# A change to a kernel

A Trainium2 kernel in raw Bass for eight cores. Each change is traced through the code before it is run; then its result is given, and at the end why.

## The inputs

From the reference program:

~~~python
D_MODEL = 1024
BATCH = 4
SEQ = 8192
DEPTH = 2
CHUNK = 64
EXPAND = 2
E_A = EXPAND * D_MODEL // 2
E_B = EXPAND * D_MODEL // 2
A_GROUPS = 8
A_BLOCK = 128
B_GROUPS = 8
CONV_WIDTH = 31
PLE_DIM = 256
NORM_EPS = 1e-6
LN_EPS = 1e-5
N_IN = 3 * E_A + 3 * E_B + 2 * D_MODEL
SPLIT_IDX = [E_A, 2 * E_A, 3 * E_A, 3 * E_A + E_B, 3 * E_A + 2 * E_B,
             3 * E_A + 3 * E_B, 3 * E_A + 3 * E_B + D_MODEL]
def setup_inputs(seed: int = 0) -> dict:
    key = jax.random.key(seed)
    ks = jax.random.split(key, 20)
    f32 = jnp.float32
    nrm = lambda k, shape, scale: jax.random.normal(k, shape, f32) * scale
    return {
        "x": nrm(ks[0], (BATCH, SEQ, D_MODEL), 1.0),
        "p": nrm(ks[1], (DEPTH, BATCH, SEQ, PLE_DIM), 1.0),
        "norm_g": 1.0 + nrm(ks[2], (DEPTH, D_MODEL), 0.05),
        "w_in": nrm(ks[3], (DEPTH, D_MODEL, N_IN), D_MODEL ** -0.5),
        "b_in": nrm(ks[4], (DEPTH, N_IN), 0.02),
        "a_ln_g": 1.0 + nrm(ks[5], (DEPTH, E_A), 0.05),
        "a_ln_b": nrm(ks[6], (DEPTH, E_A), 0.02),
        "a_ws": nrm(ks[7], (DEPTH, A_GROUPS, A_BLOCK, A_BLOCK), A_BLOCK ** -0.5),
        "a_bs": 1.0 + nrm(ks[8], (DEPTH, A_GROUPS, A_BLOCK), 0.1),
        "b_conv_w": nrm(ks[9], (DEPTH, CONV_WIDTH, E_B), CONV_WIDTH ** -0.5),
        "b_conv_b": nrm(ks[10], (DEPTH, E_B), 0.02),
        "b_gn_g": 1.0 + nrm(ks[11], (DEPTH, E_B), 0.05),
        "b_gn_b": nrm(ks[12], (DEPTH, E_B), 0.02),
        "w_pa": nrm(ks[13], (DEPTH, E_A, D_MODEL), E_A ** -0.5),
        "w_pb": nrm(ks[14], (DEPTH, E_B, D_MODEL), E_B ** -0.5),
        "w_out": nrm(ks[15], (DEPTH, D_MODEL, D_MODEL), D_MODEL ** -0.5),
        "ple_norm_g": 1.0 + nrm(ks[16], (DEPTH, D_MODEL), 0.05),
        "w_ple_gate": nrm(ks[17], (DEPTH, D_MODEL, D_MODEL), D_MODEL ** -0.5),
        "w_ple": nrm(ks[18], (DEPTH, PLE_DIM, D_MODEL), PLE_DIM ** -0.5),
        "final_g": 1.0 + nrm(ks[19], (D_MODEL,), 0.05),
    }
~~~

## The kernel

This version passes the check below. Parts that the changes do not touch are left out, as marked.

~~~python
import numpy as np
from contextlib import ExitStack
import concourse.bass as bass
import concourse.mybir as mybir
from concourse.bass_utils import run_bass_kernel_spmd
F32 = mybir.dt.float32
BF16 = mybir.dt.bfloat16
AF = mybir.ActivationFunctionType
ALU = mybir.AluOpType
NCORES = 8
D = 1024
T = 512
PRE = 128
HW = 32
# ... lines 15 to 26 left out
BCH = {k: v // 128 for k, v in WIN_OFF.items()}
# ... lines 28 to 31 left out
C_CB = 176
C_GNG = 192
C_GNB = 208
C_PLEG = 224
# ... lines 36 to 41 stand in the diff
        self.uses = [0] * n
        self.among(range(n))
    def among(self, slots):
        self.slots, self.i = list(slots), 0
    def take(self):
        s = self.slots[self.i % len(self.slots)]
        self.i += 1
        self.uses[s] += 1
        return s, self.uses[s] - 1
class Norm:
    def __init__(self, idx, bk, src, nt, gcol, dst):
        self.idx, self.bk, self.src, self.nt, self.gcol, self.dst = idx, bk, src, nt, gcol, dst
class Halo:
    def __init__(self, l, n):
        self.l, self.n, self.mate = l, n, None
        self.bk = {}
# ... lines 58 to 60 left out
        self.bk = {}
        self.n1 = self.n2 = None
class Pass:
    def __init__(self, f, l, nt, tile, last):
        self.f, self.l, self.nt, self.tile, self.last = f, l, nt, tile, last
# ... lines 66 to 68 left out
        self.bk = {}
        self.w = {}
        self.prev = self.next = None
        self.n1 = self.n2 = self.nf = None
        self.mate = self.halo = self.halo_norm = None
class Plan:
    def __init__(self, ntile):
        self.banks = Ring(8)
# ... lines 77 to 84 left out
        self.passes = [Pass(f, l, T, t, t == ntile - 1) for f, (l, t) in enumerate(todo)]
# ... lines 86 to 95 left out
            stores += 1
            p.stores = stores
# ... lines 98 to 109 stand in the diff
        return n
    def norm1(self, p):
        p.n1 = self.norm(('x', p.xb), p.nt, C_NG + p.l * 8, ('Bh', p.xb))
    def final(self, p):
        p.nf = self.norm(('x', p.xb), p.nt, C_FG, ('x', p.xb))
    def group(self, p, name, c, *wkey):
        p.bk[name, c] = self.banks.take()
        if wkey:
            self.used(p.w[wkey], p.bk[name, c])
    def used(self, w, bk):
        w['last'] = bk
    def load(self, p, *key):
        s, use = self.slots.take()
        first = p.l == 0 and key[0] != 'cw' and key not in self.seen
        if first:
            self.seen.add(key)
            self.casts[s] += 1
        else:
            self.loads[s] += 1
        p.w[key] = dict(key=key, p=p, slot=s, use=use, first=first, at=16 * (self.casts if first else self.loads)[s],
                        last=None)
        self.wseq.append(p.w[key])
    def mated(self, p, name, hh, *wkey):
        if p.mate:
            p.mate.bk[name, hh] = self.banks.take()
            if wkey:
                self.used(p.w[wkey], p.mate.bk[name, hh])
    def half(self, p, name, hh):
        self.load(p, name, hh)
        for m in range(4):
            self.group(p, name, hh * 4 + m, name, hh)
        self.mated(p, name, hh, name, hh)
    def tail(self, p):
        for hh in range(2):
# ... lines 144 to 149 left out
    def layer(self, p):
        q = p.before
        p.vb0 = self.vblocks
        self.vblocks += p.nb
        self.half(p, 'u', 0)
# ... lines 155 to 160 stand in the diff
        elif p.mate:
            self.setup = [self.banks.take() for i in range(4)]
        self.half(p, 'za', 1)
        for hh in range(2):
            self.load(p, 'v', hh)
            for b in range(p.nb):
                self.group(p, 'v', (hh, b), 'v', hh)
            self.mated(p, 'v', hh, 'v', hh)
            if hh == 0 and q and q.l == 1:
                self.final(q)
# ... lines 171 to 176 stand in the diff
        for g in range(8):
            self.group(p, 'mix', g)
        self.mated(p, 'mix', 0)
        self.half(p, 'ab', 1)
        for hh in range(2):
# ... lines 182 to 186 left out
        if p.mate:
            self.banks.among([7])
            self.mated(p, 'cv', 0)
        for hh in range(2):
            self.load(p, 'cw', hh)
            self.banks.among(range(4))
# ... lines 193 to 219 stand in the diff
    nc = bass.Bass("TRN2", target_bir_lowering=False)
    TOK = T * ntile
    NTOKIN = PRE + TOK
    plan = Plan(ntile)
    passes = plan.passes
# ... lines 225 to 227 left out
    consts_d = nc.dram_tensor("consts", [128, NCOL], F32, kind="ExternalInput").ap()
# ... lines 229 to 239 left out
    def sb(name, shape, dt):
        return es.enter_context(nc.sbuf_tensor(name, shape, dt))
    def sem(name):
        return es.enter_context(nc.semaphore(name))
    xT = [sb("xT0", [128, 8, T], F32), sb("xT1", [128, 8, T], F32)]
    Bh = [sb("Bh0", [128, 8, T], BF16), sb("Bh1", [128, 8, T], BF16)]
    Bu = sb("Bu", [128, 8, T], BF16)
    Bv = sb("Bv", [128, 8, T], BF16)
    By = sb("By", [128, 8, T], BF16)
# ... lines 249 to 252 left out
    sdev = sb("sdev", [128, 4, T], F32)
    rstd = sb("rstd", [128, 2, T], F32)
    br = sb("br", [128, 8, T], BF16)
# ... lines 256 to 262 left out
    consts = sb("consts_sb", [128, NCOL], F32)
    wsTbf = sb("wsTbf", [128, 1024], BF16)
    Ct = sb("Ct", [128, 1024], F32)
    bv2 = sb("bv2", [128, 1024], BF16)
# ... lines 267 to 274 stand in the diff
    bst = sb("bst", [128, 4, 2, 6], F32)
    bmv = sb("bmv", [128, 4, 2], F32)
    bsd = sb("bsd", [128, 4, 2], F32)
# ... lines 278 to 280 left out
    banks = [es.enter_context(nc.psum_tensor("ps%d" % i, [128, 512], F32)) for i in range(8)]
    filled = [sem("filled%d" % i) for i in range(8)]
    done = [sem("done%d" % i) for i in range(8)]
# ... lines 284 to 291 left out
    pPload = sem("pPload")
    const_dma = sem("const_dma")
# ... lines 294 to 299 stand in the diff
    squares = sem("squares")
    lnexp = sem("lnexp")
# ... lines 302 to 330 left out
    m_merged = sem("m_merged")
    m_x = sem("m_x")
# ... lines 333 to 339 stand in the diff
    x_done = sem("x_done")
    stored = sem("stored")
    def ccol(base, l, k):
        c = base + l * 8 + k
        return consts[:, c:c + 1]
# ... lines 345 to 365 left out
    sqP = inside(512, 128, BF16)
# ... lines 367 to 370 left out
    sdevP = inside(2688, 256, F32)
# ... lines 372 to 375 left out
    pgP = sdev[:, 2, 0:256].rearrange("p (c t) -> p c t", c=8)
    sigh = sdev[:, 1, 0:256].rearrange("p (c t) -> p c t", c=8)
    ct1 = sdev[:].rearrange("p a t -> p (a t)")[:, 0:1024]
# ... lines 379 to 384 stand in the diff
    HALF_COPIES = 16 * 16
# ... lines 386 to 413 left out
    def wview(s, nk=8):
        if nk == 8:
            return wring[:, s, :].rearrange("p (k n) -> p k n", k=8)
        return wring[:, s, 0:2048].rearrange("p (k n) -> p k n", k=2)
    def wload_of(w):
        return (wcast if w['first'] else wload)[w['slot']]
    def tensor_program(h):
        def group(bk, wv, m, rhs, nt, nk=8):
            b, k = bk
            if k:
                h.wait_ge(done[b], k)
            for kc in range(nk):
                ins = h.matmul(banks[b][:, :nt], lhsT=wv[:, kc, m * 128:(m + 1) * 128], rhs=rhs[:, kc, :nt],
                               start=(kc == 0), stop=(kc == nk - 1))
            ins.then_inc(filled[b])
        def halfblock(p, name, hh, rhs, nt):
            w = p.w[name, hh]
            h.wait_ge(wload_of(w), w['at'])
            for m in range(4):
                group(p.bk[name, hh * 4 + m], wview(w['slot']), m, rhs, nt)
        def mate_half(name, hh, rhs):
# ... lines 435 to 439 left out
            for m in range(4):
                for kc in range(8):
                    ins = h.matmul(banks[b][:, m * n:(m + 1) * n], lhsT=wview(w['slot'])[:, kc, m * 128:(m + 1) * 128],
                                   rhs=rhs[:, kc, :], start=(kc == 0), stop=(kc == 7))
            ins.then_inc(filled[b])
        def halfblock_by_k(p, name, rhs, ready, base):
            w = p.w[name, 0]
            h.wait_ge(wload_of(w), w['at'])
# ... lines 448 to 452 left out
            for kc in range(8):
                h.wait_ge(ready, base + kc + 1)
                for m in range(4):
                    b, k = p.bk[name, m]
                    ins = h.matmul(banks[b][:, :p.nt], lhsT=wv[:, kc, m * 128:(m + 1) * 128],
# ... lines 458 to 472 stand in the diff
                l, hh = divmod(i, 2)
# ... lines 474 to 477 left out
        def values(p, hh):
            w = p.w['v', hh]
            h.wait_ge(wload_of(w), w['at'])
            wv = wview(w['slot'])
            for blk in range(p.nb):
# ... lines 483 to 485 left out
                rows = slice(32 * blk, 32 * blk + 32)
# ... lines 487 to 541 left out
        def mate_conv_half(w, hh):
# ... lines 543 to 546 left out
            for q in range(4):
                c = 4 * hh + q
                for j in range(8):
                    for g in range(4):
                        o = q * 1024 + j * 128 + g * 32
                        ins = h.matmul(banks[b][32 * g:32 * g + 32, c * HW:(c + 1) * HW],
                                       lhsT=wring[:, w['slot'], o:o + 32],
                                       rhs=hshP[:, c, g, HW - 4 * j:2 * HW - 4 * j], start=(c == 0 and j == 0), stop=(j == 7),
                                       tile_position=(0, 32 * g), skip_group_check=True)
            if hh == 1:
                ins.then_inc(filled[b])
        def mate_centre():
            b, k = mate.bk['cv', 0]
            h.wait_ge(m_cev, 1)
            h.matmul(banks[b][:, 0:8 * HW], lhsT=nj128_bf[:], rhs=brP.rearrange("p c t -> p (c t)"),
                     start=False, stop=True, skip_group_check=True).then_inc(m_centred)
        def mate_variance():
            b, k = mate.bk['var', 0]
# ... lines 565 to 585 stand in the diff
                if hh == 0:
                    halfblock_by_k(p, 'pg', Bh[p.xb], normed, 8 * p.n2.idx)
# ... lines 588 to 590 left out
                if p.mate:
                    h.wait_ge(normed, 8 * mate.n2.idx + 8)
                    mate_half('pg', hh, Bhh)
                h.wait_ge(wload_of(w), w['at'])
# ... lines 595 to 609 left out
        def first_layer(p):
# ... lines 611 to 634 left out
            mate_half('ga', 0, BhP[:, :, last])
            centre_half(p, 0)
            h.wait_ge(mix_done, 8 * p.f + 8)
# ... lines 638 to 646 stand in the diff
            centre_half(p, 1)
# ... lines 648 to 657 stand in the diff
            halfblock(p, 'pb', 1, By, p.nt)
            mate_half('pb', 1, yP)
            halfblock_by_k(p, 'out', Bu, merged, 8 * p.f)
# ... lines 661 to 667 left out
            norm(p.next.n1)
        def layer(p):
            q, hb = p.before, Bh[p.xb]
# ... lines 671 to 678 stand in the diff
            halfblock(p, 'za', 1, hb, p.nt)
            if q and q.l < p.l:
# ... lines 681 to 690 stand in the diff
            mix(p)
            halfblock(p, 'ab', 1, hb, p.nt)
            for hh in range(2):
                halfblock(p, 'zb', hh, hb, p.nt)
            if p.halo:
                h.wait_ge(normed, 8 * p.halo.n.idx + 8)
                for hh in range(2):
                    halfblock(p.halo, 'gt', hh, Bhh, HW)
# ... lines 699 to 717 stand in the diff
            halfblock(p, 'out', 1, Bu, p.nt)
        h.wait_ge(setup_dve, SETUP_SMALL)
        norm(passes[0].n1)
# ... lines 721 to 724 left out
        norm(p.n2)
        tail(p)
        norm(p.nf)
# ... lines 728 to 736 stand in the diff
                h.wait_ge(normed, 8 * (n.idx - 1))
            h.activation(out=rstd[:, r, :nt], in_=banks[b][:, :nt], func=AF.Ln, bias=eps[:, 0:1],
                         scale=1.0 / D).then_inc(done[b])
            h.wait_ge(done[b], k + 1)
            h.activation(out=rstd[:, r, :nt], in_=rstd[:, r, :nt], func=AF.Exp, scale=-0.5).then_inc(lnexp)
        def square(n, kc):
            h.activation(out=By[:, kc, :n.nt], in_=norm_in(n, kc), func=AF.Square).then_inc(squares)
# ... lines 744 to 759 left out
        def glu_half(p, hh):
            for m in range(4):
# ... lines 762 to 766 left out
                h.activation(out=sig[:, c, :p.nt], in_=banks[b][:, :p.nt], func=AF.Sigmoid,
                             bias=bcol(p.l, BCH['gt'] + c)).then_inc(done[b])
        def halo_half(o, hh):
            for c in range(4 * hh, 4 * hh + 4):
                b, k = o.bk['gt', c]
# ... lines 772 to 780 stand in the diff
                h.wait_ge(done[ba], ka + 1)
                h.activation(out=sig[:, c, :p.nt], in_=banks[b][:, :p.nt], func=AF.Tanh,
                             bias=half_bias(p.l, name, c), scale=0.5).then_inc(done[b])
        def conv_copy_half(p, hh):
            for c in range(4 * hh, 4 * hh + 4):
# ... lines 786 to 791 left out
                h.activation(out=br[:, c % 4, :p.nt], in_=banks[b][:, :p.nt], func=AF.Identity,
                             bias=ccol(C_CB, p.l, c)).then_inc(cev)
        def conv_square_half(p, hh):
            for c in range(4 * hh, 4 * hh + 4):
                b, k = p.bk['cv', c]
                h.wait_ge(centred, 8 * p.f + c + 1)
                h.activation(out=br[:, 4 + c % 4, :p.nt], in_=banks[b][:, :p.nt], func=AF.Square,
                             bias=ccol(C_CB, p.l, c)).then_inc(csq)
# ... lines 800 to 816 stand in the diff
        def mate_half(name, hh, out, func, bias=True):
# ... lines 818 to 820 left out
            for m in range(4):
                c = 4 * hh + m
                ins = h.activation(out=out[:, c, :], in_=banks[b][:, m * n:(m + 1) * n], func=func,
                                   **(dict(bias=bcol(0, BCH[name] + c)) if bias else {}))
            ins.then_inc(done[b])
# ... lines 826 to 840 left out
        def mate_conv_copy():
# ... lines 842 to 844 left out
            for c in range(8):
                ins = h.activation(out=brP[:, c, :], in_=banks[b][:, c * HW:(c + 1) * HW], func=AF.Identity,
                                   bias=ccol(C_CB, 0, c))
            ins.then_inc(m_cev)
        def mate_conv_square():
            b, k = mate.bk['cv', 0]
            h.wait_ge(m_centred, 1)
            for c in range(8):
                ins = h.activation(out=sqP[:, c * HW:(c + 1) * HW], in_=banks[b][:, c * HW:(c + 1) * HW],
                                   func=AF.Square, bias=ccol(C_CB, 0, c))
            ins.then_inc(m_csq)
# ... lines 856 to 862 stand in the diff
            b, k = mate.bk['cv', 0]
            h.wait_ge(done[b], k + 1)
            for c in range(8):
                ins = h.activation(out=brP[:, c, :], in_=sdevP[:, c * HW:(c + 1) * HW], func=AF.Silu,
                                   bias=ccol(C_GNB, 0, c), scale=ccol(C_GNG, 0, c))
            ins.then_inc(m_csilu)
        def u_half(p, hh):
            for c in range(4 * hh, 4 * hh + 4):
                b, k = p.bk['u', c]
                h.wait_ge(filled[b], k + 1)
                h.activation(out=Bu[:, c, :p.nt], in_=banks[b][:, :p.nt], func=AF.Gelu_apprx_tanh,
                             bias=bcol(p.l, BCH['u'] + c)).then_inc(done[b])
# ... lines 875 to 897 left out
        def v_half(p, hh):
            for blk in range(p.nb):
                b, k = p.bk['v', (hh, blk)]
                h.wait_ge(filled[b], k + 1)
                h.activation(out=gv[:, blk, hh * 512:(hh + 1) * 512], in_=banks[b][:, :],
                             func=AF.Gelu_apprx_tanh).then_inc(done[b])
# ... lines 904 to 916 left out
        def first_layer(p):
# ... lines 918 to 954 left out
            mate_gate_half('gb', 1)
            conv_silu_half(p, 1)
            mate_conv_silu()
# ... lines 958 to 976 stand in the diff
            za_half(p, 1)
            if q and q.nf:
                squares_result(q.nf, q)
            if p.halo_norm:
                h.wait_ge(m_x, 2)
                for kc in range(8):
# ... lines 983 to 992 stand in the diff
            zb_half(p, 0)
# ... lines 994 to 997 left out
            conv_copy_half(p, 0)
# ... lines 999 to 1035 stand in the diff
                h.scalar_tensor_tensor(
                    out=norm_out(n, kc), in0=norm_in(n, kc), scalar=consts[:, n.gcol + kc:n.gcol + kc + 1],
                    in1=rstd[:, r, :n.nt], op0=ALU.mult, op1=ALU.mult).then_inc(normed)
# ... lines 1039 to 1041 left out
        def glu_chunks(p, hh):
            for c in range(4 * hh, 4 * hh + 4):
# ... lines 1044 to 1047 left out
                h.scalar_tensor_tensor(
                    out=hglu[:, c, HW:HW + p.nt], in0=banks[b][:, :p.nt], scalar=bcol(p.l, BCH['ab'] + c),
                    in1=sig[:, c, :p.nt], op0=ALU.add, op1=ALU.mult).then_inc(done[b])
# ... lines 1051 to 1059 left out
        def head_copy(p, hh):
# ... lines 1061 to 1063 left out
            if p.mate:
                b, k = mate.bk['ab', hh]
                h.wait_ge(done[b], k + 1)
                h.tensor_scalar(out=hglu[:, cs, 0:HW], in0=hgluP[:, cs, HW:2 * HW],
                                scalar1=consts[:, C_FLAG:C_FLAG + 1], scalar2=None, op0=ALU.mult).then_inc(heads)
            elif p.tile == 0:
# ... lines 1070 to 1073 left out
                h.tensor_scalar(out=hglu[:, cs, 0:HW], in0=tails[:, p.l, cs, :],
                                scalar1=consts[:, C_FLAG:C_FLAG + 1], scalar2=None, op0=ALU.mult).then_inc(heads)
            else:
                h.wait_ge(tailed, p.tails_before)
                h.tensor_copy(out=hglu[:, cs, 0:HW], in_=tails[:, p.l, cs, :]).then_inc(heads)
        def tail_copy(p):
            for c in range(8):
                b, k = p.bk['ab', c]
# ... lines 1082 to 1099 stand in the diff
                h.tensor_tensor(out=By[:, c, :nt], in0=br[:, c % 4, :nt], in1=Bv[:, c, :nt],
                                op=ALU.mult).then_inc(cy)
        def gated_half(p, hh):
            nt = p.nt
            for c in range(4 * hh, 4 * hh + 4):
# ... lines 1105 to 1108 left out
                h.scalar_tensor_tensor(out=F16[:, c, :nt], in0=sig[:, c, :nt], scalar=1.0, in1=banks[b][:, :nt],
                                       op0=ALU.add, op1=ALU.mult).then_inc(done[b])
        def za_half(p, hh):
            for c in range(4 * hh, 4 * hh + 4):
                b, k = p.bk['za', c]
                h.wait_ge(done[b], k + 1)
                h.tensor_tensor(out=Bu[:, c, :p.nt], in0=Bu[:, c, :p.nt], in1=br[:, c % 4, :p.nt],
                                op=ALU.mult).then_inc(za_done)
        def v_statistics(p):
            for blk in range(p.nb):
                for a in range(2):
                    b, k = p.bk['v', (a, blk)]
                    h.wait_ge(done[b], k + 1)
# ... lines 1122 to 1127 stand in the diff
            h.scalar_tensor_tensor(out=bsd[:, 0:p.nb, 1], in0=bmv[:, 0:p.nb, 0], scalar=-1.0,
                                   in1=bsd[:, 0:p.nb, 0], op0=ALU.mult, op1=ALU.mult).then_inc(vscale)
# ... lines 1130 to 1208 left out
            h.tensor_tensor(out=FP[:, cs, :], in0=bank4(mate.bk['pa', hh]), in1=sigP[:, cs, 0:HW],
                            op=ALU.mult).then_inc(done[b])
# ... lines 1211 to 1238 left out
        def mate_ple_add(hh):
            cs = slice(4 * hh, 4 * hh + 4)
# ... lines 1241 to 1244 left out
            h.tensor_tensor(out=tmpP[:, cs, :], in0=bank4(mate.bk['ple', hh]), in1=pgP[:, cs, :],
                            op=ALU.mult).then_inc(done[b])
            h.wait_ge(done[b], k + 1)
            h.tensor_tensor(out=xP[:, cs, PRE - HW:PRE], in0=xP[:, cs, PRE - HW:PRE], in1=tmpP[:, cs, :],
                            op=ALU.add).then_inc(m_x)
        def first_layer(p):
            za_half(p, 0)
            mate_za(0)
            setup_sums()
# ... lines 1254 to 1259 stand in the diff
            for hh in range(2):
                if hh == 1:
                    mixed(p)
                    mate_mixed()
                glu_chunks(p, hh)
# ... lines 1265 to 1276 stand in the diff
            mate_conv_out()
            for hh in range(2):
# ... lines 1279 to 1287 left out
        def layer(p):
            q = p.before
            if q:
                norm(q.n2)
            za_half(p, 0)
            if q:
# ... lines 1294 to 1303 stand in the diff
                glu_half(p, hh)
            if not p.last:
                tail_copy(p)
# ... lines 1307 to 1318 stand in the diff
                merge_half(p, hh)
            for hh in range(2):
                out_half(p, hh)
        def merge_half(p, hh):
            nt = p.nt
            for c in range(4 * hh, 4 * hh + 4):
# ... lines 1325 to 1328 left out
                h.scalar_tensor_tensor(out=tmp[:, c % 2, :nt], in0=sig[:, c, :nt], scalar=1.0,
                                       in1=banks[b][:, :nt], op0=ALU.add, op1=ALU.mult).then_inc(done[b])
# ... lines 1331 to 1340 left out
        def build_conv(l):
            for hh in range(2):
                o = C_CW + 256 * l + 128 * hh
                h.tensor_tensor(
# ... lines 1345 to 1347 left out
                    op=ALU.mult).then_inc(cw_built)
        def setup_sums():
            for i, (b, k) in enumerate(plan.setup):
                l, hh = divmod(i, 2)
                h.wait_ge(filled[b], k + 1)
                for gg in range(4):
                    g = hh * 4 + gg
                    c = (ct1 if l else Ct)[:, g * 128:(g + 1) * 128]
                    ins = h.scalar_tensor_tensor(out=c, in0=banks[b][:, gg * 128:(gg + 1) * 128],
# ... lines 1357 to 1366 stand in the diff
        h.wait_ge(const_dma, 16)
        for l in range(NL):
            c = C_BIN + l * 64 + BCH['ga']
            h.tensor_scalar(out=halfb[:, 16 * l:16 * l + 16], in0=consts[:, c:c + 16], scalar1=0.5, scalar2=None,
                            op0=ALU.mult).then_inc(halved)
# ... lines 1372 to 1376 left out
        h.memset(wst3[64:128, :, 0:64], 0.0).then_inc(setup_dve)
        h.wait_ge(setup_dve, 9)
        h.tensor_copy(out=wsTbf[:], in_=wst_stage[:, 0:1024]).then_inc(setup_dve)
        h.tensor_copy(out=ws1, in_=wst_stage[:, 1024:2048]).then_inc(setup_dve)
# ... lines 1381 to 1476 left out
        first = passes[0]
# ... lines 1478 to 1590 left out
        base, hh = n[:-1], int(n[-1])
# ... lines 1592 to 1599 left out
def _consts(inp, flag):
    c = np.zeros((128, NCOL), np.float32)
    for l in range(2):
# ... lines 1603 to 1606 left out
        lags = np.zeros((32, 1024), np.float32)
        lags[:CW] = np.asarray(inp['b_conv_w'][l], np.float32)[::-1]
        lags = lags.reshape(8, 4, 8, 4, 32).transpose(1, 4, 2, 0, 3)
# ... lines 1610 to 1615 stand in the diff
    return np.ascontiguousarray(a.reshape(nt, -1, 128).transpose(2, 1, 0))
# ... lines 1617 to 1621 left out
def _make_in_maps(layers, xs, inp):
    B, S, _ = xs.shape
    half = S // 2
# ... lines 1625 to 1632 left out
    for core in range(2 * B):
# ... lines 1634 to 1649 left out
    half = S // 2
    out = np.empty((B, S, D), np.float32)
    for core in range(2 * B):
# ... lines 1653 to 1656 left out
def _run(layers, xs, inp):
    B, S, _ = xs.shape
# ... lines 1659 to 1666 left out
~~~

## The check

Each version is built for the chip and then run in the instruction-level simulator with its race detector on. The run must end, and the outputs must be finite and agree with the reference within bounds. A version can fail by a data race, a semaphore race, a deadlock, NaN or inf, wrong values, a read of memory that it has not written, or a refusal by the build. The simulator fills memory that was never written with NaN and refuses most reads of bytes that still belong to an earlier tile.

## Change 1, to the kernel above

~~~diff
--- before.py
+++ after.py
@@ -36,6 +36,7 @@
 C_FG = 240
 C_CW = 248
 C_FLAG = 760
+C_LOW = 761
 NCOL = 768
 class Ring:
     def __init__(self, n):
@@ -98,12 +99,25 @@
         self.stores = stores
         first = self.passes[0]
         self.norm1(first)
+        self.total(first.n1)
         first.mate = Mate()
         first.mate.n1 = self.norm(('xP', 0), PRE, C_NG, ('BhP', 0))
+        self.total(first.mate.n1)
         for p in self.passes:
             self.layer(p)
         self.tail(p)
         self.final(p)
+        self.total(p.nf)
+    def total(self, n):
+        n.tot = self.banks.take()
+    def chunks(self, p, name, hh, ms):
+        if 0 in ms:
+            self.load(p, name, hh)
+        for m in ms:
+            self.group(p, name, 4 * hh + m, name, hh)
+    def spread(self, p, cs):
+        for c in cs:
+            self.group(p, 'rep', c)
     def norm(self, src, nt, gcol, dst):
         n = Norm(self.norms, self.banks.take(), src, nt, gcol, dst)
         self.norms += 1
@@ -155,6 +169,8 @@
         if q:
             self.n2(q)
         self.half(p, 'u', 1)
+        if q:
+            self.total(q.n2)
         self.half(p, 'za', 0)
         if q:
             self.tail(q)
@@ -171,6 +187,10 @@
             if hh == 0 and p.prev and p.prev.mate:
                 self.halo_of_1 = Halo(1, self.norm(('xP', PRE - HW), HW, C_NG + 8, 'Bhh'))
                 p.halo_norm = p.next.halo = self.halo_of_1
+        if q and q.l == 1:
+            self.total(q.nf)
+        if p.halo_norm:
+            self.total(p.halo_norm.n)
         self.half(p, 'gt', 0)
         self.half(p, 'ab', 0)
         self.half(p, 'gt', 1)
@@ -193,27 +213,46 @@
             for c in range(4 * hh, 4 * hh + 4):
                 self.group(p, 'cv', c, 'cw', hh)
             self.banks.among(range(4, 7 if p.mate else 8))
-            for name in (('ga', 0), ('pa', 0), 'var', ('ga', 1)) if hh == 0 else (('pa', 1), ('gb', 0), 'var', ('gb', 1)):
-                if name == 'var':
-                    for c in range(4 * hh, 4 * hh + 4):
-                        self.group(p, 'var', c)
-                    if hh == 1:
-                        self.mated(p, 'var', 0)
-                    if hh == 0 and p.next and not p.mate:
-                        self.norm1(p.next)
-                else:
-                    self.half(p, *name)
+            first, second = (('ga', 'pa'), ('pa', 'gb'))[hh]
+            self.half(p, first, hh)
+            if p.mate:
+                self.half(p, second, 0)
+                self.group(p, 'var', hh)
+                if hh == 1:
+                    self.mated(p, 'var', 0)
+                self.half(p, ('ga', 'gb')[hh], 1)
+                self.spread(p, range(4 * hh, 4 * hh + 4))
+                continue
+            if hh == 0 and p.next:
+                self.norm1(p.next)
+            self.chunks(p, second, 0, (0, 1))
+            if hh == 0 and p.next:
+                self.total(p.next.n1)
+            if hh == 0:
+                self.chunks(p, second, 0, (2,))
+            self.group(p, 'var', hh)
+            self.chunks(p, second, 0, (3,) if hh == 0 else (2, 3))
+            third = ('ga', 'gb')[hh]
+            self.chunks(p, third, 1, (0,))
+            self.spread(p, (4 * hh, 4 * hh + 1))
+            self.chunks(p, third, 1, (1,))
+            self.spread(p, (4 * hh + 2, 4 * hh + 3))
+            self.chunks(p, third, 1, (2, 3))
         self.banks.among(range(8))
         for name in ('pb', 'out'):
             for hh in range(2):
                 self.half(p, name, hh)
         if p.mate:
             self.n2(p)
+            self.total(p.n2)
             p.mate.n2 = self.norm(('xP', PRE - HW), HW, C_PLEG, 'Bhh')
+            self.total(p.mate.n2)
             self.tail(p)
             self.norm1(p.next)
+            self.total(p.next.n1)
         elif not p.next:
             self.n2(p)
+            self.total(p.n2)
     def n2(self, p):
         p.n2 = self.norm(('x', p.xb), p.nt, C_PLEG + p.l * 8, ('Bh', p.xb))
 def build_program(ntile):
@@ -267,8 +306,8 @@
     Eb = sb("Eb", [128, 128], BF16)
     mask = sb("mask_sb", [128, 32], F32)
     halfb = sb("halfb", [128, 32], F32)
+    sixteenth = sb("sixteenth", [128, 128], BF16)
     ones_bf = sb("ones_bf", [128, 128], BF16)
-    j128_bf = sb("j128_bf", [128, 128], BF16)
     nj128_bf = sb("nj128_bf", [128, 128], BF16)
     eps = sb("eps", [128, 2], F32)
     dummy = sb("dmy_sb", [128, 2], F32)
@@ -294,6 +333,9 @@
     setup_dma = sem("setup_dma")
     setup_dve = sem("setup_dve")
     halved = sem("halved")
+    nhigh = sem("nhigh")
+    chigh = sem("chigh")
+    csplit = sem("csplit")
     bv_set = sem("bv_set")
     aside = sem("aside")
     swapped = sem("swapped")
@@ -333,7 +375,6 @@
     cev = sem("cev")
     centred = sem("centred")
     csq = sem("csq")
-    cexp = sem("cexp")
     csilu = sem("csilu")
     cy = sem("cy")
     merged = sem("merged")
@@ -379,6 +420,11 @@
     hsh_flat = hsh[:].rearrange("p a b t -> p (a b t)")
     cw_stage = [hsh_flat[:, 0:4096], hsh_flat[:, 4096:8192]]
     gv = F16[:].rearrange("p (b h) t -> p b (h t)", h=2)
+    nhi, nsplit = By[:, 0, :], By[:, 1, :]
+    vhi, vsplit = br[:, 4, :], br[:, 5, :]
+    vln = br[:, 6:8, :].rearrange("p a t -> p (a t)").bitcast(F32)
+    vrs = br[:, 2:4, :].rearrange("p a t -> p (a t)").bitcast(F32)
+    low = consts[:, C_LOW:C_LOW + 1]
     vhat = Bv[:].rearrange("p (b h) t -> p b (h t)", h=2)
     mate = passes[0].mate
     SETUP_DMA = 16 * 6
@@ -458,15 +504,27 @@
                                    rhs=rhs[:, kc, :p.nt], start=(kc == 0), stop=(kc == 7))
                     if kc == 7:
                         ins.then_inc(filled[b])
-        def norm(n):
+        def sums(n):
             b, k = n.bk
             if k:
                 h.wait_ge(done[b], k)
             for kc in range(8):
                 h.wait_ge(squares, 8 * n.idx + kc + 1)
-                ins = h.matmul(banks[b][:, :n.nt], lhsT=ones_bf[:], rhs=By[:, kc, :n.nt],
-                               start=(kc == 0), stop=(kc == 7))
+                g = kc % 4
+                ins = h.matmul(banks[b][32 * g:32 * g + 32, :n.nt], lhsT=ones_bf[:, 0:32], rhs=By[:, kc, :n.nt],
+                               start=(kc < 4), stop=(kc >= 4), tile_position=(0, 32 * g), skip_group_check=True)
             ins.then_inc(filled[b])
+        def total(n):
+            bs, ks = n.bk
+            h.wait_ge(done[bs], ks + 1)
+            b, k = n.tot
+            if k:
+                h.wait_ge(done[b], k)
+            h.matmul(banks[b][:, :n.nt], lhsT=sixteenth[:], rhs=nsplit[:, :n.nt], start=True,
+                     stop=True).then_inc(filled[b])
+        def norm(n):
+            sums(n)
+            total(n)
         def setup():
             h.wait_ge(setup_dve, SETUP_ALL)
             for i, (b, k) in enumerate(plan.setup):
@@ -565,21 +623,38 @@
             if k:
                 h.wait_ge(done[b], k)
             h.wait_ge(m_csq, 1)
-            h.matmul(banks[b][:, 0:8 * HW], lhsT=j128_bf[:], rhs=sqP, start=True, stop=True).then_inc(filled[b])
+            h.matmul(banks[b][:, 0:8 * HW], lhsT=nj128_bf[:], rhs=sqP, start=True, stop=True).then_inc(filled[b])
         def centre_half(p, hh):
             for c in range(4 * hh, 4 * hh + 4):
                 b, k = p.bk['cv', c]
                 h.wait_ge(cev, 8 * p.f + c + 1)
                 h.matmul(banks[b][:, :p.nt], lhsT=nj128_bf[:], rhs=br[:, c % 4, :p.nt], start=False, stop=True,
                          skip_group_check=True).then_inc(centred)
-        def variance_half(p, hh):
-            for c in range(4 * hh, 4 * hh + 4):
-                b, k = p.bk['var', c]
+        def variance(p, hh):
+            b, k = p.bk['var', hh]
+            if k:
+                h.wait_ge(done[b], k)
+            for m in range(4):
+                h.wait_ge(csq, 8 * p.f + 4 * hh + m + 1)
+                ins = h.matmul(banks[b][32 * m:32 * m + 32, :p.nt], lhsT=nj128_bf[:, 0:32], rhs=br[:, 4 + m, :p.nt],
+                               start=True, stop=True, tile_position=(0, 32 * m), skip_group_check=True)
+            ins.then_inc(filled[b])
+        def spread_chunks(p, cs):
+            for c in cs:
+                b, k = p.bk['rep', c]
                 if k:
                     h.wait_ge(done[b], k)
-                h.wait_ge(csq, 8 * p.f + c + 1)
-                h.matmul(banks[b][:, :p.nt], lhsT=j128_bf[:], rhs=br[:, 4 + c % 4, :p.nt],
-                         start=True, stop=True).then_inc(filled[b])
+            h.wait_ge(csplit, 2 * p.f + cs[0] // 4 + 1)
+            for c in cs:
+                b, k = p.bk['rep', c]
+                rows = slice(32 * (c % 4), 32 * (c % 4) + 32)
+                h.matmul(banks[b][:, :p.nt], lhsT=sixteenth[rows, :], rhs=vsplit[rows, :p.nt], start=True, stop=True,
+                         tile_position=(32 * (c % 4), 0), skip_group_check=True).then_inc(filled[b])
+        def chunks(p, name, hh, ms, rhs):
+            w = p.w[name, hh]
+            h.wait_ge(wload_of(w), w['at'])
+            for m in ms:
+                group(p.bk[name, hh * 4 + m], wview(w['slot']), m, rhs, p.nt)
         def tail(p):
             w = p.w['ple',]
             for hh in range(2):
@@ -638,9 +713,11 @@
             halfblock(p, 'pa', 0, Bu, p.nt)
             h.wait_ge(m_mix, 1)
             mate_half('pa', 0, uP)
-            variance_half(p, 0)
+            variance(p, 0)
             halfblock(p, 'ga', 1, hb, p.nt)
             mate_half('ga', 1, BhP[:, :, last])
+            for c in range(4):
+                spread_chunks(p, (c,))
             conv_half(p, 1)
             halfblock(p, 'pa', 1, Bu, p.nt)
             mate_half('pa', 1, uP)
@@ -648,10 +725,12 @@
             mate_centre()
             halfblock(p, 'gb', 0, hb, p.nt)
             mate_half('gb', 0, BhP[:, :, last])
-            variance_half(p, 1)
+            variance(p, 1)
             mate_variance()
             halfblock(p, 'gb', 1, hb, p.nt)
             mate_half('gb', 1, BhP[:, :, last])
+            for c in range(4, 8):
+                spread_chunks(p, (c,))
             halfblock_by_k(p, 'pb', By, cy, 8 * p.f)
             h.wait_ge(m_cy, 1)
             mate_half('pb', 0, yP)
@@ -671,8 +750,10 @@
             h.wait_ge(normed, 8 * p.n1.idx + 8)
             halfblock(p, 'u', 0, hb, p.nt)
             if q:
-                norm(q.n2)
+                sums(q.n2)
             halfblock(p, 'u', 1, hb, p.nt)
+            if q:
+                total(q.n2)
             halfblock(p, 'za', 0, hb, p.nt)
             if q:
                 tail(q)
@@ -681,10 +762,14 @@
                 h.wait_ge(swapped, 16 * 6)
             values(p, 0)
             if q and q.nf:
-                norm(q.nf)
+                sums(q.nf)
             if p.halo_norm:
-                norm(p.halo_norm.n)
+                sums(p.halo_norm.n)
             values(p, 1)
+            if q and q.nf:
+                total(q.nf)
+            if p.halo_norm:
+                total(p.halo_norm.n)
             halfblock(p, 'gt', 0, hb, p.nt)
             halfblock(p, 'ab', 0, hb, p.nt)
             halfblock(p, 'gt', 1, hb, p.nt)
@@ -699,19 +784,32 @@
                     halfblock(p.halo, 'ab', hh, Bhh, HW)
             conv_half(p, 0)
             halfblock(p, 'ga', 0, hb, p.nt)
+            if p.next:
+                sums(p.next.n1)
             centre_half(p, 0)
             h.wait_ge(mix_done, 8 * p.f + 8)
-            halfblock(p, 'pa', 0, Bu, p.nt)
-            variance_half(p, 0)
+            chunks(p, 'pa', 0, (0, 1), Bu)
             if p.next:
-                norm(p.next.n1)
-            halfblock(p, 'ga', 1, hb, p.nt)
+                total(p.next.n1)
+            chunks(p, 'pa', 0, (2,), Bu)
+            variance(p, 0)
+            chunks(p, 'pa', 0, (3,), Bu)
+            chunks(p, 'ga', 1, (0,), hb)
+            spread_chunks(p, (0, 1))
+            chunks(p, 'ga', 1, (1,), hb)
+            spread_chunks(p, (2, 3))
+            chunks(p, 'ga', 1, (2, 3), hb)
             conv_half(p, 1)
             halfblock(p, 'pa', 1, Bu, p.nt)
             centre_half(p, 1)
-            halfblock(p, 'gb', 0, hb, p.nt)
-            variance_half(p, 1)
-            halfblock(p, 'gb', 1, hb, p.nt)
+            chunks(p, 'gb', 0, (0, 1), hb)
+            variance(p, 1)
+            chunks(p, 'gb', 0, (2, 3), hb)
+            chunks(p, 'gb', 1, (0,), hb)
+            spread_chunks(p, (4, 5))
+            chunks(p, 'gb', 1, (1,), hb)
+            spread_chunks(p, (6, 7))
+            chunks(p, 'gb', 1, (2, 3), hb)
             halfblock_by_k(p, 'pb', By, cy, 8 * p.f)
             halfblock(p, 'pb', 1, By, p.nt)
             halfblock_by_k(p, 'out', Bu, merged, 8 * p.f)
@@ -728,9 +826,13 @@
     def scalar_program(h):
         def ln_table():
             h.activation(out=dummy[:, 1:2], in_=dummy[:, 0:1], func=AF.Ln)
+        def high(n):
+            b, k = n.bk
+            h.wait_ge(filled[b], k + 1)
+            h.activation(out=nhi[:, :n.nt], in_=banks[b][:, :n.nt], func=AF.Identity).then_inc(nhigh)
         def rsqrt(n):
             nt = n.nt
-            b, k = n.bk
+            b, k = n.tot
             r = n.idx % 2
             h.wait_ge(filled[b], k + 1)
             if n.idx >= 2:
@@ -772,9 +874,9 @@
                 h.wait_ge(filled[b], k + 1)
                 h.activation(out=sigh[:, c, :], in_=banks[b][:, :HW], func=AF.Sigmoid,
                              bias=bcol(o.l, BCH['gt'] + c)).then_inc(done[b])
-        def gate_half(p, name, hh):
+        def gate_half(p, name, hh, ms=None):
             prior = dict(ga='ab', gb='pa')[name]
-            for c in range(4 * hh, 4 * hh + 4):
+            for c in ms or range(4 * hh, 4 * hh + 4):
                 b, k = p.bk[name, c]
                 h.wait_ge(filled[b], k + 1)
                 ba, ka = p.bk[prior, c]
@@ -800,17 +902,16 @@
         def conv_rsqrt_half(p, hh):
             nt = p.nt
             ln_table()
-            for c in range(4 * hh, 4 * hh + 4):
-                b, k = p.bk['var', c]
-                h.wait_ge(filled[b], k + 1)
-                h.activation(out=sdev[:, c % 4, :nt], in_=banks[b][:, :nt], func=AF.Ln,
-                             bias=eps[:, 1:2]).then_inc(done[b])
-                h.wait_ge(done[b], k + 1)
-                h.activation(out=sdev[:, c % 4, :nt], in_=sdev[:, c % 4, :nt], func=AF.Exp,
-                             scale=-0.5).then_inc(cexp)
+            b, k = p.bk['var', hh]
+            h.wait_ge(filled[b], k + 1)
+            h.activation(out=vln[:, :nt], in_=banks[b][:, :nt], func=AF.Ln, bias=eps[:, 1:2],
+                         scale=-1.0).then_inc(done[b])
+            h.wait_ge(done[b], k + 1)
+            h.activation(out=vhi[:, :nt], in_=vln[:, :nt], func=AF.Exp, scale=-0.5).then_inc(chigh)
+            h.activation(out=vrs[:, :nt], in_=vln[:, :nt], func=AF.Exp, scale=-0.5).then_inc(chigh)
         def conv_silu_half(p, hh):
             for c in range(4 * hh, 4 * hh + 4):
-                b, k = p.bk['cv', c]
+                b, k = p.bk['rep', c]
                 h.wait_ge(done[b], k + 1)
                 h.activation(out=br[:, c % 4, :p.nt], in_=sdev[:, c % 4, :p.nt], func=AF.Silu,
                              bias=ccol(C_GNB, p.l, c), scale=ccol(C_GNG, p.l, c)).then_inc(csilu)
@@ -856,7 +957,8 @@
         def mate_conv_rsqrt():
             b, k = mate.bk['var', 0]
             h.wait_ge(filled[b], k + 1)
-            h.activation(out=sdevP, in_=banks[b][:, 0:8 * HW], func=AF.Ln, bias=eps[:, 1:2]).then_inc(done[b])
+            h.activation(out=sdevP, in_=banks[b][:, 0:8 * HW], func=AF.Ln, bias=eps[:, 1:2],
+                         scale=-1.0).then_inc(done[b])
             h.wait_ge(done[b], k + 1)
             h.activation(out=sdevP, in_=sdevP, func=AF.Exp, scale=-0.5).then_inc(m_cexp)
         def mate_conv_silu():
@@ -958,19 +1060,24 @@
             squares_out(p)
             b, k = mate.bk['out', 1]
             h.wait_ge(done[b], k + 1)
+            high(p.n2)
             rsqrt(p.n2)
             for kc in range(8):
                 square(mate.n2, kc)
+            high(mate.n2)
             rsqrt(mate.n2)
             ple_gates(p)
             squares_loaded(p.next)
+            high(p.next.n1)
             rsqrt(p.next.n1)
         def layer(p):
             q = p.before
             u_half(p, 0)
             if q:
+                high(q.n2)
+            u_half(p, 1)
+            if q:
                 rsqrt(q.n2)
-            u_half(p, 1)
             za_half(p, 0)
             if q:
                 ple_gates(q)
@@ -983,10 +1090,14 @@
                     square(p.halo_norm.n, kc)
             v_half(p, 0)
             if q and q.nf:
+                high(q.nf)
+            if p.halo_norm:
+                high(p.halo_norm.n)
+            v_half(p, 1)
+            if q and q.nf:
                 rsqrt(q.nf)
             if p.halo_norm:
                 rsqrt(p.halo_norm.n)
-            v_half(p, 1)
             glu_half(p, 0)
             v_normalize(p)
             glu_half(p, 1)
@@ -999,37 +1110,55 @@
             if p.next:
                 squares_loaded(p.next)
             gate_half(p, 'ga', 0)
+            if p.next:
+                high(p.next.n1)
             conv_square_half(p, 0)
-            conv_rsqrt_half(p, 0)
+            ln_table()
             if p.next:
                 rsqrt(p.next.n1)
-            gate_half(p, 'ga', 1)
+            conv_rsqrt_half(p, 0)
+            gate_half(p, 'ga', 1, (4, 5))
             conv_silu_half(p, 0)
+            gate_half(p, 'ga', 1, (6, 7))
             conv_copy_half(p, 1)
             conv_square_half(p, 1)
-            gate_half(p, 'gb', 0)
+            gate_half(p, 'gb', 0, (0, 1))
             conv_rsqrt_half(p, 1)
-            gate_half(p, 'gb', 1)
+            gate_half(p, 'gb', 0, (2, 3))
+            gate_half(p, 'gb', 1, (4, 5))
             conv_silu_half(p, 1)
+            gate_half(p, 'gb', 1, (6, 7))
             squares_out(p)
         h.wait_ge(setup_dve, SETUP_SMALL)
         squares_loaded(passes[0])
+        high(passes[0].n1)
         rsqrt(passes[0].n1)
         h.wait_ge(xPload, 16)
         for kc in range(8):
             square(mate.n1, kc)
+        high(mate.n1)
         rsqrt(mate.n1)
         h.wait_ge(const_dma, 16)
         h.wait_ge(halved, 2)
         first_layer(passes[0])
         for p in passes[1:]:
             layer(p)
+        high(p.n2)
         rsqrt(p.n2)
         ple_gates(p)
         squares_result(p.nf, p)
+        high(p.nf)
         rsqrt(p.nf)
     def vector_program(h):
+        def split(n):
+            b, k = n.bk
+            h.wait_ge(nhigh, n.idx + 1)
+            h.scalar_tensor_tensor(out=nsplit[:, :n.nt], in0=nhi[:, :n.nt], scalar=low, in1=banks[b][:, :n.nt],
+                                   op0=ALU.mult, op1=ALU.add).then_inc(done[b])
         def norm(n):
+            split(n)
+            scale(n)
+        def scale(n):
             r = n.idx % 2
             h.wait_ge(lnexp, n.idx + 1)
             for kc in range(8):
@@ -1082,18 +1211,28 @@
                 h.wait_ge(done[b], k + 1)
             h.wait_ge(heads, p.head + 2)
             h.tensor_copy(out=tails[:, p.l], in_=hglu[:, :, T:T + HW]).then_inc(tailed)
+        def centred_half(p, hh):
+            for c in range(4 * hh, 4 * hh + 4):
+                b, k = p.bk['cv', c]
+                h.wait_ge(centred, 8 * p.f + c + 1)
+                if 8 * p.f + c >= 4:
+                    h.wait_ge(csilu, 8 * p.f + c - 3)
+                h.tensor_scalar(out=sdev[:, c % 4, :p.nt], in0=banks[b][:, :p.nt], scalar1=ccol(C_CB, p.l, c),
+                                scalar2=None, op0=ALU.add).then_inc(done[b])
         def conv_half(p, hh):
             nt = p.nt
-            for c in range(4 * hh, 4 * hh + 4):
-                b, k = p.bk['cv', c]
-                h.wait_ge(cexp, 8 * p.f + c + 1)
-                h.scalar_tensor_tensor(
-                    out=sdev[:, c % 4, :nt], in0=banks[b][:, :nt], scalar=ccol(C_CB, p.l, c),
-                    in1=sdev[:, c % 4, :nt], op0=ALU.add, op1=ALU.mult).then_inc(done[b])
+            h.wait_ge(chigh, 2 * (2 * p.f + hh + 1))
+            h.scalar_tensor_tensor(out=vsplit[:, :nt], in0=vhi[:, :nt], scalar=low, in1=vrs[:, :nt],
+                                   op0=ALU.mult, op1=ALU.add).then_inc(csplit)
+            for c in range(4 * hh, 4 * hh + 4):
+                b, k = p.bk['rep', c]
+                h.wait_ge(filled[b], k + 1)
+                h.tensor_tensor(out=sdev[:, c % 4, :nt], in0=banks[b][:, :nt], in1=sdev[:, c % 4, :nt],
+                                op=ALU.mult).then_inc(done[b])
         def conv_out_half(p, hh):
             nt = p.nt
             if hh == 0 and p.next and not p.mate:
-                b, k = p.next.n1.bk
+                b, k = p.next.n1.tot
                 h.wait_ge(filled[b], k + 1)
             for c in range(4 * hh, 4 * hh + 4):
                 h.wait_ge(csilu, 8 * p.f + c + 1)
@@ -1122,6 +1261,7 @@
                     h.bn_stats(out=bst[:, blk, a, :], in_=gv[:, blk, a * 512:(a + 1) * 512]).then_inc(vstat)
                 h.wait_ge(vstat, 2 * (p.vb0 + blk + 1))
                 h.bn_aggr(out=bmv[:, blk, :], in_=bst[:, blk, :, :].rearrange("p a n -> p (a n)")).then_inc(bstat)
+        def v_scales(p):
             h.wait_ge(vsqrt, p.f + 1)
             h.reciprocal(out=bsd[:, 0:p.nb, 0], in_=bsd[:, 0:p.nb, 0]).then_inc(vscale)
             h.wait_ge(vscale, 2 * p.f + 1)
@@ -1254,6 +1394,7 @@
             za_half(p, 1)
             mate_za(1)
             v_statistics(p)
+            v_scales(p)
             mate_statistics()
             h.wait_ge(cw_stored, 16 * 2)
             build_conv(1)
@@ -1265,12 +1406,15 @@
                 mate_glu(hh)
                 head_copy(p, hh)
             tail_copy(p)
+            h.wait_ge(aside, 16 * 4)
+            centred_half(p, 0)
             gated_half(p, 0)
             mate_gated(0)
             conv_half(p, 0)
             conv_out_half(p, 0)
             gated_half(p, 1)
             mate_gated(1)
+            centred_half(p, 1)
             conv_half(p, 1)
             mate_conv()
             conv_out_half(p, 1)
@@ -1294,10 +1438,15 @@
                 ple_add(q)
             za_half(p, 1)
             if q and q.nf:
-                norm(q.nf)
+                split(q.nf)
             if p.halo_norm:
-                norm(p.halo_norm.n)
+                split(p.halo_norm.n)
             v_statistics(p)
+            if q and q.nf:
+                scale(q.nf)
+            if p.halo_norm:
+                scale(p.halo_norm.n)
+            v_scales(p)
             for hh in range(2):
                 if hh == 1:
                     mixed(p)
@@ -1307,12 +1456,16 @@
             if p.halo:
                 halo_half(p.halo, 0)
                 halo_half(p.halo, 1)
+            if p.next:
+                split(p.next.n1)
+            centred_half(p, 0)
             gated_half(p, 0)
             conv_half(p, 0)
+            conv_out_half(p, 0)
             if p.next:
-                norm(p.next.n1)
-            conv_out_half(p, 0)
+                scale(p.next.n1)
             gated_half(p, 1)
+            centred_half(p, 1)
             conv_half(p, 1)
             conv_out_half(p, 1)
             for hh in range(2):
@@ -1357,10 +1510,10 @@
                                                  scalar=ccol(C_LNB, l, g), in1=c, op0=ALU.mult, op1=ALU.add)
                 ins.then_inc(done[b])
         h.memset(ones_bf[:], 1.0).then_inc(setup_dve)
+        h.memset(sixteenth[:], 0.0625).then_inc(setup_dve)
         h.memset(dummy[:], 1.0).then_inc(setup_dve)
         h.memset(eps[:, 0:1], 1e-6).then_inc(setup_dve)
         h.memset(eps[:, 1:2], 1e-5).then_inc(setup_dve)
-        h.memset(j128_bf[:], 1.0 / 128.0).then_inc(setup_dve)
         h.memset(nj128_bf[:], -1.0 / 128.0).then_inc(setup_dve)
         h.memset(bv_stage[0:33, :], 0.0).then_inc(setup_dve)
         h.memset(hglu[:].rearrange("p b c -> p (b c)"), 0.0).then_inc(setup_dve)
@@ -1610,6 +1763,7 @@
         c[:, C_CW + l * 256:C_CW + (l + 1) * 256] = lags.reshape(128, 256)
     c[:, C_FG:C_FG + 8] = _colT(inp['final_g'])
     c[:, C_FLAG] = flag
+    c[:, C_LOW] = np.where(np.arange(128) % 32 < 16, 0.0, -1.0)
     return c
 def _feature_major(a):
     nt = a.shape[0]
~~~

### Trace

1. Hunks in order.
- `C_LOW = 761`, a consts column below `NCOL = 768`.
- Plan: `n.tot` bank per norm, `chunks`, `spread`, one `var` bank per half, four `rep` banks per half.
- `j128_bf` goes and `sixteenth` comes, the same shape. Semaphores `nhigh`, `chigh`, `csplit` come; `cexp` goes.
- Aliases: `nhi`, `nsplit` in By chunks 0 and 1; `vhi`, `vsplit`, `vln`, `vrs` in br chunks 4, 5, 6-7 and 2-3.
- TensorE: `sums`, `total`, `variance`, `spread_chunks`, new order.
- ScalarE: `high`, one Ln and two Exp per half, split gates.
- VectorE: `split`, `scale`, `centred_half`, `v_scales`, a wait on `aside`.
- Memsets and `_consts`.

2. Arithmetic of the norm. Group g of `sums` adds chunks g and g+4 into partitions 32g to 32g+31, with `start=(kc < 4)`. A start clears one quadrant of the bank, so the four groups keep apart. `low` is 0 on rows 0-15 of each 32 and -1 on rows 16-31, so `nsplit` holds the rounded sum and then its remainder. `total` with 0.0625 gives 4 groups of 16(hi+lo)/16, the full sum. `Ln` keeps `scale=1.0 / D`. The values agree.

3. Arithmetic of the variance. `nj128_bf` gives minus the variance and `scale=-1.0` restores it, in the mate as well. `variance` fills quadrant m with chunk m. `spread` uses K=32 rows at 32m, and 16(hi+lo)/16 returns the inverse deviation on all 128 rows. `sdev` holds `cv + C_CB` and is multiplied by it. This is the old product.

4. Is every new byte written before it is read? The removed and added memset keep the count of 9 for `wait_ge(setup_dve, 9)`. `sixteenth` is second, ahead of the eps memsets. `SETUP_SMALL` is left out, so its exact reach is not shown. `low` arrives with consts, which VectorE awaits by `const_dma`. The host fills column 761.

5. By aliases. `high` writes chunk 0 after `filled[n.bk]`, when all eight squares were read. `split` waits `nhigh`; `total` waits `done[bs]`, ks+1. Can later squares overwrite `nsplit` too soon? ScalarE runs `rsqrt` first, which waits `filled` of `n.tot`. `conv_out_half` also writes By, and its wait moved to `p.next.n1.tot`. Closed.

6. br aliases. `vln` and `vhi` overwrite squares only after `filled` of `var`, whose increment is on the last of four matmuls. `vrs` covers br 2-3, read by centring; `conv_square_half` already waited for all four `centred`. SiLU writes br 2-3 after `done` of `rep`, which follows `csplit`. Conv squares of half 1 overwrite `vsplit` after `conv_silu_half(p, 0)` waited for all four rep products. Closed in the printed layer; the first layer's scalar middle is left out.

7. Banks of a middle pass, ring 4-7.
- ga 0-3 take 4,5,6,7; n1.bk 4; pa 0,1 take 5,6; n1.tot 7; pa2 4; var 5; pa3 6; ga4 7; rep0,1 4,5; ga5 6; rep2,3 7,4; ga6,7 5,6.
- TensorE order matches this plan line for line.
- Can rep2 stall on bank 7? It needs ga4 evacuated, and ScalarE does `gate_half(p, 'ga', 1, (4, 5))` before SiLU; ga5 needs bank 6, released by `gated_half` on pa3. rep3 on bank 4 needs rep0's product, already fillable.
- Half 1: pa 7,4,5,6; gb0,1 7,4; var 5; gb2,3 6,7; gb4 4; rep4,5 5,6; gb5 7; rep6,7 4,5; gb6,7 6,7. Scalar order gb 0-1, rsqrt, gb 2-3, gb 4-5, SiLU releases each before it is awaited.
No cycle.

8. First layer uses ring 4-6 and spreads one chunk at a time; rep3 reuses rep0's bank after its `done`. Vector order centred, gated, conv agrees with TensorE's centre, pa, variance, spread. `wait_ge(aside, 16 * 4)` guards `ct1` inside sdev; its increments are left out.

9. Other deferred norms. q.n2: `sums` after u0, `total` after u1, scalar `high`, u1, `rsqrt`; VectorE's split comes with `norm(q.n2)`. q.nf: split before `v_statistics`, scale after it, `v_scales` after that. `total` after values needs only the split. No cycle; `nhigh` follows norm indices.

10. sdev writes moved to VectorE. `centred_half` for half 1 waits `csilu` 8f+1 to 8f+4, which frees chunk c-4. For pass f half 0 it waits for the previous pass's half 1. `sigh` is read by VectorE earlier, and TensorE waits for `done` of those reads' banks before it raises the `centred` that `centred_half` waits for. The product's read of sdev follows `filled` of rep, which follows `csplit`, issued after the centred writes on the strict FIFO engine.

11. Does early `done` of cv free the bank under ScalarE? `centred_half` releases it, while `conv_square_half` may still read. The next write is `conv_half(p, 1)`, and TensorE earlier passes `variance(p, 0)`, which waits csq 8f+1 to 8f+4. After half 1 the next write of these banks is `pb`, covered by `variance(p, 1)`. No overwrite.

12. One overlap remains: ScalarE Square and VectorE `tensor_scalar` both read cv bank c, with `centred` the only wait that they share. Formerly `cexp` ordered them. The Trainium skill's PSUM page counts simultaneous ScalarE and VectorE reads of one bank and quadrant as a collision. Nothing printed separates them: VectorE arrives after `split(p.next.n1)`, and ScalarE after `high`, at nearly the same time. No bytes change, so as a memory hazard it is read against read; it fails only if the check's bank-conflict test counts reads.

13. `variance` writes four column tiles of one bank, and `spread_chunks` puts different row tiles in different banks or after a `done`. The skill's row-tile collision is avoided.

14. Weighing: values, banks and waits close. The riskiest new access is the double read of step 12; the overwrite it could bring is closed by `h.wait_ge(csq, 8 * p.f + 4 * hh + m + 1)`. The forecast is a pass, with a bank conflict as the main alternative.

Verdict before the run: it passes the check (chance of passing: 64 in 100).

### Result

The version failed with a data race.

~~~text
PsumBankConflict: PSUM bank conflict (core 0): Activation READ(ps0) and the earlier DVE READ(ps0) both use PSUM bank 0, partitions 0-31, and nothing orders them: the earlier instruction is DVE instruction #137 and engine Activation is only synchronized with DVE instructions through #134.
Prior Instruction I-28279 : DVE TensorScalarPtr out=[dt.float32@sdev_set:[[2048, 128], [1, 512]]] in=[dt.float32@ps0_set:[[512, 128], [1, 512]], dt.float32@consts_sb_set+176:[[768, 128], [1, 1]]] op0=AluOpType.add reverse0=False op1=AluOpType.bypass reverse1=False apply_transpose=False is_tensor_scalar_addr=False is_scalar_tensor_tensor=False is_tensor_tensor_scan=False negate_second_output=False  update:S[done0]++1
Current Instruction I-23413 : ACT Activation out=[dt.bfloat16@br_set+2048:[[4096, 128], [1, 512]]] in=[dt.float32@ps0_set:[[512, 128], [1, 512]], dt.float32@consts_sb_set+176:[[768, 128], [1, 1]], 1, 0] func=ActivationFunctionType.Square  update:S[csq]++1
~~~

## Trying a fix

Step 12 found this fault: the DVE READ(ps0) of `centred_half` is instruction #137, the Activation READ(ps0) is the Square raising `csq`, and Activation is synchronized with DVE only through #134. Waiting for `csq` in `centred_half` orders the pair in both halves.

~~~diff
--- before.py
+++ after.py
@@ -1215,5 +1215,5 @@
             for c in range(4 * hh, 4 * hh + 4):
                 b, k = p.bk['cv', c]
-                h.wait_ge(centred, 8 * p.f + c + 1)
+                h.wait_ge(csq, 8 * p.f + c + 1)
                 if 8 * p.f + c >= 4:
                     h.wait_ge(csilu, 8 * p.f + c - 3)
~~~

The Square waits for `centred` and raises `csq` on completion, so the new wait also covers the centring matmul. In the printed layer no square depends on a later `gated_half` or `conv_half`, so no cycle appears, and `done` of cv now follows both readers. The first layer's left-out scalar order and its uses of the new By and br aliases are the remaining risk, since a second race could have been hidden. A pass is more likely. Chance of passing: 75 in 100.

The patched version failed with a data race.

~~~text
RaceCondition: Single-core race (core 0)
WRITE(dmy_sb) without proper synchronization with prior op WRITE(dmy_sb) which is Activation instruction #2132, but this WRITE is only synchronized with Activation instructions through #2123.
Prior Instruction I-27888 : ACT Activation out=[dt.float32@dmy_sb_set+1:[[2, 128], [1, 1]]] in=[dt.float32@dmy_sb_set:[[2, 128], [1, 1]], 0, 1, 0] func=ActivationFunctionType.Ln 
Current Instruction I-27889 : ACT Activation out=[dt.float32@dmy_sb_set+1:[[2, 128], [1, 1]]] in=[dt.float32@dmy_sb_set:[[2, 128], [1, 1]], 0, 1, 0] func=ActivationFunctionType.Ln 
~~~

### A second try, on top of the first

The bank conflict is gone; another fault that it hid now shows. The message names two Activation writes of `dmy_sb`: the current Ln, I-27889, is ordered only through Activation #2123, while the prior Ln, I-27888, is #2132. In `layer`, change 1 added `ln_table()` ahead of `if p.next:`, and `conv_rsqrt_half(p, 0)` opens with its own `ln_table()`. Between them `rsqrt(p.next.n1)` raises `done[b]` by its Ln and waits for that count, which also covers the earlier dummy write. In the pass without a next, that call is skipped and the two writes stand back to back. A repair can leave one write there or put a completed wait or an explicit drain between the two. The added table load serves the next norm only, so it belongs under `if p.next:`.

~~~diff
--- before.py
+++ after.py
@@ -1114,6 +1114,6 @@
                 high(p.next.n1)
             conv_square_half(p, 0)
-            ln_table()
             if p.next:
+                ln_table()
                 rsqrt(p.next.n1)
             conv_rsqrt_half(p, 0)
~~~

With a next pass, the wait inside `rsqrt` still separates the two dummy writes; without one, only the write in `conv_rsqrt_half` is left, and the ACT waits since the previous pass's dummy write cover that one. No semaphore or bank count changes. The remaining risk is a fault later in the final pass, or wrong values, since neither has been reached by the check. The arithmetic and the alias orders recounted from the printed code hold, so a pass is likely. Chance of passing: 82 in 100.

The patched version passed the check.

The passing run confirms that both reported faults are gone. The `csq` wait was seen to clear the bank conflict in the run before; the moved `ln_table()` in this one. The patch cures them: it gives up the overlap of the two bank reads, which the conflict forbids anyway, and a repeated dummy Ln in the pass without a next. The first layer's scalar order is left out, so that the new `csq` wait makes no cycle there rests on the runs and not on a reading of the code. No run showed a need for another place to mend. The patched version was not run on a chip.

## Why change 1 failed

The Trainium skill's PSUM page decides the first case: two engines on one bank and quadrant collide, reads included. Before the change the `cexp` chain ran after the squares. On a chip colliding reads mostly return wrong data, so harm is possible whenever the two overlap.

The second rule is the detector's: two writes of the same bytes need a completed wait or an explicit drain between them, on one engine too, TensorE's matmuls apart. Formerly the printed `ln_table()` call, in `conv_rsqrt_half`, was followed by a waited Ln. No printed line reads `dummy[:, 1:2]`, so no wrong value on a chip is shown to follow from this second fault.

The trace in hindsight. Step 12 found the exact pair and the lost order, then set it aside: "No bytes change, so as a memory hazard it is read against read". Step 14 forecast a pass on that ground. The check fails a version for a data race, and the result classes this bank conflict as one. With `centred` as the only wait that both lines shared, the pair was unordered whatever the timing.

Step 14's closing line, `h.wait_ge(csq, 8 * p.f + 4 * hh + m + 1)`, holds TensorE's later matmuls only and says nothing between the two readers. Step 11 is right about overwriting but asked only that.

The second fault escaped the trace. Step 1 lists the Ln and Exp of each half, but no step follows the added `ln_table()` into the pass where `if p.next:` skips `rsqrt`. Step 14's "values, banks and waits close" therefore claimed too much. The patched version mends both places.

Step 7's bank counts for a middle pass hold on a recount for half 0 only. `among` sets `i` to 0, so half 1 starts again at bank 4: pa 4,5,6,7; gb0,1 4,5; var 6; gb2,3 7,4; gb4 5; rep4,5 6,7; gb5 4; rep6,7 5,6; gb6,7 7,4. The step let the ring run on from half 0 and is one bank off there; neither failure turns on it. Step 4's `SETUP_SMALL` remark is fair.

To carry over. When a change gives a second engine its own read of a PSUM bank in the same quadrant, look for a semaphore that orders the two readers; a shared producer's count does not, and two reads collide as well as a read and a write. Then follow each added write through the pass in which the conditional call after it is skipped.
